# A change to a kernel

A Trainium2 kernel in raw Bass. Each change is traced through the code before it is run; then its result is given, and at the end why.

## The inputs

From the reference program:

~~~python
D_MODEL = 1024
BATCH = 1
SEQ = 2048
DEPTH = 1
PL_DIM = 256
MIX_WIDTH = D_MODEL
DIFF_WIDTH = MIX_WIDTH // 2
RWKV_WIDTH = MIX_WIDTH - DIFF_WIDTH
DIFF_HEAD_DIM = 64
DIFF_HEADS = DIFF_WIDTH // (2 * DIFF_HEAD_DIM)
RWKV_HEAD = 64
RWKV_HEADS = RWKV_WIDTH // RWKV_HEAD
D_DECAY_LORA = 64
D_AAA_LORA = 64
D_GATE_LORA = 160
IN_COLS = 3 * DIFF_WIDTH + 3 * RWKV_WIDTH
ROPE_THETA = 10000.0
Q_BLOCK = 128
NORM_EPS = 1e-6
SUBLN_EPS = 1e-5
GN_EPS = 64e-5
N_GROUPS = 4
EXPERTS_PER_GROUP = 8
N_EXPERTS = N_GROUPS * EXPERTS_PER_GROUP
TOP_K = 2
D_EXPERT = 512
MOE_BLOCK = 128
MAX_POS_OFFSET = 1024
kernel_name = "hymba_diffattn_rwkv7_hmoe_block"
~~~

The reference program's inputs, by name, type and shape:

~~~text
x: float32 [1, 2048, 1024]
p: float32 [1, 1, 2048, 256]
positions: int32 [1, 2048]
attn_norm_g: float32 [1, 1024]
w_in: float32 [1, 1024, 3072]
q_norm_g: float32 [1, 64]
k_norm_g: float32 [1, 64]
lambda_q1: float32 [1, 64]
lambda_k1: float32 [1, 64]
lambda_q2: float32 [1, 64]
lambda_k2: float32 [1, 64]
diff_out_g: float32 [1, 128]
mu_rkv: float32 [1, 3, 512]
mu_wag: float32 [1, 3, 1024]
w0: float32 [1, 512]
w_lora_a: float32 [1, 1024, 64]
w_lora_b: float32 [1, 64, 512]
a0: float32 [1, 512]
a_lora_a: float32 [1, 1024, 64]
a_lora_b: float32 [1, 64, 512]
g_lora_a: float32 [1, 1024, 160]
g_lora_b: float32 [1, 160, 512]
k_k: float32 [1, 512]
k_a: float32 [1, 512]
r_k: float32 [1, 8, 64]
gn_w: float32 [1, 512]
gn_b: float32 [1, 512]
w_out: float32 [1, 1024, 1024]
moe_norm_g: float32 [1, 1024]
w_group: float32 [1, 1024, 4]
w_expert_router: float32 [1, 4, 1024, 8]
w_gate: float32 [1, 32, 1024, 512]
w_up: float32 [1, 32, 1024, 512]
w_down: float32 [1, 32, 512, 1024]
w_pl: float32 [1, 256, 1024]
pl_norm_g: float32 [1, 1024]
pl_gate_norm_g: float32 [1, 1024]
w_pl_gate: float32 [1, 1024, 1024]
~~~

## The kernel

This version passes the check below. Parts that the changes do not touch are left out, as marked.

~~~python
import math
from contextlib import ExitStack, nullcontext
import numpy as np
import concourse.bass as bass
from concourse import mybir
F32 = mybir.dt.float32
I32 = mybir.dt.int32
BF16 = mybir.dt.bfloat16
U32 = mybir.dt.uint32
ALU = mybir.AluOpType
ACT = mybir.ActivationFunctionType
AX = mybir.AxisListType
P = 128
SEQ, D = 2048, 1024
TILES = SEQ // P
KD = D // P
# ... lines 17 to 25 left out
BANK = 512
# ... lines 27 to 33 left out
def phase_project(nc, t, ident):
    KP = KD // W_PIECES
    order = []
# ... lines 37 to 59 left out
    with ExitStack() as ctx:
        sb = lambda n, s, d=F32: ctx.enter_context(nc.sbuf_tensor(n, s, d))
        sems = []
        def sem(name):
            sems.append(t["semctx"].enter_context(nc.semaphore(name)))
            return sems[-1]
        ps = lambda n, s: ctx.enter_context(nc.psum_tensor(n, s, F32))
# ... lines 67 to 69 left out
        junk = sb("x_squares", [P, D], BF16)
# ... lines 71 to 82 left out
        ss = sb("sumsq", [P, 2]); rstd = sb("rstd", [P, 2])
# ... lines 84 to 93 left out
        pT = ps("p_hT", [P, 2, BANK]); pZ = ps("p_z", [P, BANKS, BANK]); pL = ps("p_l1", [P, BANK]); pLT = ps("p_l1T", [P, BANK])
# ... lines 95 to 101 left out
        ss_done = sem("A_ss"); rstd_done = sem("A_rstd"); hn_done = sem("A_hn")
# ... lines 103 to 120 left out
        def landing(n):
            room = (qsq, by_cos, by_sin, qkT) if n < 3 * W_PIECES else (x_sb[0], x_sb[1], hT[0], hT[1])
            room = room[n % W_PIECES][:]
            flat = room if len(room.shape) == 2 else room.rearrange("p a b -> p (a b)")
# ... lines 125 to 130 left out
        def _(sp):
# ... lines 132 to 148 left out
            def store(key):
                n, (name, i) = STAGED[key], key
                rows = slice(i * P, (i + 1) * P)
                if name == "v":
                    dst = t["v"][rows, :]
                elif name[0:2] in MIXED:
                    c = MIXED.index(name[0:2])
                    now = t["zn"] if name in MIXED else t["zr"][1:SEQ + 1, :]
                    dst = now[rows, c * BANK:(c + 1) * BANK]
                else:
                    dst = t["lo"][("w", "a", "g").index(name), rows, :]
                sp.wait_ge(staged[n % Z_STAGES], n // Z_STAGES + 1)
                sp.dma_start(dst, stage[n % Z_STAGES][:]).then_inc(out_dma[n % Z_STAGES], 16)
# ... lines 162 to 235 left out
        def _(pool):
# ... lines 237 to 243 left out
            def rsqrt(out, sums, mean):
                n = out.shape[1]
                pool.tensor_tensor(ms[:, 0:n], sums, pw[:, mean, 0:n], ALU.mult)
                pool.drain()
                pool.tensor_tensor(ms[:, 0:n], ms[:, 0:n], pw[:, 2, 0:n], ALU.add)
                pool.drain()
                return pool.tensor_tensor(out, ms[:, 0:n], pw[:, 3, 0:n], ALU.pow)
# ... lines 251 to 259 left out
        def _(act):
# ... lines 261 to 266 left out
            def square(i):
                act.wait_ge(x_in[i % 2], 16 * (i // 2 + 1))
                nc.scalar.activation(junk[:], x_sb[i % 2][:], ACT.Square, accum_out=ss[:, i % 2:i % 2 + 1]).then_inc(ss_done, 1)
# ... lines 270 to 350 left out
        def _(dve):
            def split(n):
                c, k = piece(n)
                dve.wait_ge(w_high, n + 1)
                part = lambda b: w_part(c, b)[:, k, :].bitcast(F32R)
# ... lines 356 to 366 left out
            def low(i):
                dve.wait_ge(h_high, i + 1)
                part = lambda k: hs[i % 3][:, k, :, :].bitcast(F32R)
# ... lines 370 to 463 left out
            def rotate(i):
# ... lines 465 to 473 left out
                flat = lambda x: x.rearrange("p g (h d) -> p (g h) d", h=2)
# ... lines 475 to 611 left out
def phase_attention(nc, t, ident, spent=()):
# ... lines 613 to 634 left out
    with ExitStack() as ctx:
        sb = lambda n, s, d=F32: ctx.enter_context(nc.sbuf_tensor(n, s, d))
        sem = lambda n: t["semctx"].enter_context(nc.semaphore(n))
        ps = lambda n, s: ctx.enter_context(nc.psum_tensor(n, s, F32))
# ... lines 639 to 664 left out
        def part(h, row):
# ... lines 666 to 762 left out
        def _(dve):
# ... lines 764 to 807 left out
            def combine(g, u):
                a, b = u * BANK, u * BANK + U[g][u]
                for j in range(CH[g]):
                    lo, hi = max(a, EDGE[g][j]), min(b, EDGE[g][j + 1])
                    if lo < hi:
                        p0, p1 = prob[g % 2][0][:, lo:hi], prob[g % 2][1][:, lo:hi]
                        last = nc.vector.scalar_tensor_tensor(p0, p1, kap[:, j:j + 1], p0, ALU.mult, ALU.add)
                last.then_inc(attn_done, 1)
# ... lines 816 to 906 left out
        self.sem, self.at = sem, {n: k + 1 for k, n in enumerate(names)}
# ... lines 908 to 943 left out
def phase_rwkv(nc, t, ident):
    with ExitStack() as ctx:
        sb = lambda n, s, d=F32: ctx.enter_context(nc.sbuf_tensor(n, s, d))
        sem = lambda n: t["semctx"].enter_context(nc.semaphore(n))
# ... lines 948 to 964 left out
        S = [two(f"c_S{k}", [P, 4, DH]) for k in range(2)]
# ... lines 966 to 969 left out
        ps = ctx.enter_context(nc.psum_tensor("p_ring", [P, 8, BANK], F32))
        z_in = [sem(f"C_z_in{k}") for k in range(2)]; g_in = [sem(f"C_g_in{k}") for k in range(2)]; par = sem("C_params"); o_out = sem("C_out")
        cs_p = sem("C_masks"); passed = sem("C_passed")
        PE = Events(sem("C_pe"), PE_JOBS); AC = Events(sem("C_act"), ACT_EV)
# ... lines 974 to 995 left out
        def _(sp):
# ... lines 997 to 1010 left out
            def store(i, k):
                p = slice(k * P // 2, (k + 1) * P // 2)
                sp.dma_start(t["mix"][(i - 1) * P + k * P // 2:(i - 1) * P + (k + 1) * P // 2, RW:2 * RW], yo[p, :]).then_inc(o_out, 16)
# ... lines 1014 to 1024 left out
            for i in range(TILES):
                more = i + 2 < TILES
# ... lines 1027 to 1489 left out
GROUPS, PER_GROUP = 4, 8
EXPERTS = GROUPS * PER_GROUP
DX = 512
KX = DX // P
BLOCKS = 2 * SEQ // P + EXPERTS
SLOTS = 3
DOWN_SLOTS = 2
# ... lines 1497 to 1500 left out
PL = 256
def first_pairs_last(eng, n, body):
    body(0, 0)
    body(1, 1)
    with eng.Fori(1, n // 2 - 1) as j:
        body(j * 2, 0)
        body(j * 2 + 1, 1)
    body(n - 2, 0)
    body(n - 1, 1)
def known(i):
    return i if isinstance(i, int) else None
# ... lines 1512 to 1515 left out
def load_matrix(sp, t, dst, name, e, landed):
    sp.dma_start(dst, t[name][bass.ds(e, 1)].rearrange("o (k p) n -> p (o k) n", p=P)).then_inc(landed, 16)
def split_high(nc, high, src):
    return nc.scalar.copy(high, src)
def split_low(nc, low, src, high):
    return nc.vector.tensor_tensor(low, src, high, ALU.subtract)
def matmul_split(nc, out, lhsT, rhs, steps, start=True, stop=True):
    for k in range(steps):
        for n, (a, b) in enumerate(PARTS):
            last = nc.tensor.matmul(out, lhsT(a, k), rhs(b, k), start=(start and k == 0 and n == 0),
                                    stop=(stop and k == steps - 1 and n == len(PARTS) - 1))
    return last
# ... lines 1528 to 1544 left out
def phase_out(nc, t, ident, logits, emb):
    with ExitStack() as ctx:
        sb = lambda n, s, d=F32: ctx.enter_context(nc.sbuf_tensor(n, s, d))
        sem = lambda n: t["semctx"].enter_context(nc.semaphore(n))
        w_sb = nc.alloc_sbuf_tensor_at("d_w_out", [P, KD, D], F32, offset=emb["at"]); w2 = [sb(f"d_w_out_part{k}", [P, KD, D], F32R) for k in range(2)]; wr = sb("d_w_router", [P, KD, GROUPS + EXPERTS]); gain = sb("d_gain", [P, D])
        mix = [sb(f"d_mix{s}", [P, D]) for s in range(2)]; x = [sb(f"d_x{s}", [P, D]) for s in range(2)]
# ... lines 1551 to 1557 stand in the diff
        s_w = [sem(f"D_w_out{h}") for h in range(2)]; w_high = sem("D_w_high"); w_low = sem("D_w_low"); s_par = sem("D_params")
        mix_in = [sem(f"D_mix_in{s}") for s in range(2)]; x_in = [sem(f"D_x_in{s}") for s in range(2)]
        mT_psum = sem("D_mixT_psum"); mT_a = sem("D_mixT_lo"); mT_d = sem("D_mixT_hi"); out_done = sem("D_out")
        x1_half = [sem(f"D_x1_half{h}") for h in range(2)]; x1_done = sem("D_x1"); ss_done = sem("D_ss"); rstd_done = sem("D_rstd"); h2_done = sem("D_h2"); h2_out = [sem(f"D_h2_store{s}") for s in range(2)]; x1_out = [sem(f"D_x1_store{s}") for s in range(2)]; zeroed = sem("D_zeros"); z_out = sem("D_zero_blocks")
        hT_psum = sem("D_h2T_psum"); hT_a = sem("D_h2T_lo"); hT_d = sem("D_h2T_hi"); lg_psum = sem("D_logits_psum"); lg_sb = sem("D_logits")
        passed = sem("D_passed")
        block = ctx.enter_context(nc.Block())
        @block.sync
        def _(sp):
            def load_mix(i, s):
                sp.dma_start(mix[s][:], t["mix"][bass.ds(i * P, P), :]).then_inc(mix_in[s], 16)
            def load_x(i, s):
                sp.dma_start(x[s][:], t["x"][bass.ds(i * P, P), :]).then_inc(x_in[s], 16)
# ... lines 1571 to 1583 left out
            def step(i, s):
                more = known(i) is None or i < TILES - 2
                if more:
                    sp.wait_ge(mT_psum, i + 1)
                    load_mix(i + 2, s)
                sp.dma_start(t["y"][bass.ds(i * 2 * P + BLOCKS // 2 * P, 2 * P), :].rearrange("(b p) n -> p b n", p=P),
                             zeros[:].unsqueeze(1).broadcast_to([P, 2, D])).then_inc(z_out, 16)
                sp.wait_ge(x1_done, i + 1)
                sp.dma_start(t["x1"][bass.ds(i * P, P), :], x1[s][:]).then_inc(x1_out[s], 16)
                if more:
                    load_x(i + 2, s)
                sp.wait_ge(h2_done, i + 1)
                sp.dma_start(t["h2"][bass.ds(i * P, P), :], h2[s][:]).then_inc(h2_out[s], 16)
                if known(i) == 1:
                    sp.wait_ge(w_low, 2)
                    sp.dma_start(w_pl[:], t["w_pl"].rearrange("(k p) n -> p k n", p=P)).then_inc(emb["in"], 16)
                    sp.dma_start(emb["p"][:], t["p"].rearrange("(t p) n -> p t n", p=P)).then_inc(emb["in"], 16)
# ... lines 1601 to 1607 left out
        def _(pool):
            pool.memset(zeros[:], 0.0).then_inc(zeroed, 1)
            rsqrt = Rsqrt(pool, sb, "d_rsqrt", sem("D_rsqrt"))
            def step(i, s):
                pool.wait_ge(ss_done, i + 1)
                pool.sem_inc(passed, 1)
                rsqrt(rstd[:, s:s + 1], ss[:, s:s + 1], i, rstd_done)
            first_pairs_last(pool, TILES, step)
        @block.scalar
        def _(act):
            def copy_mT(i, s):
                act.wait_ge(mT_psum, i + 1)
                split_high(nc, mixT[s][0][:].rearrange("p (a k) n -> p a (k n)", a=2), p_mT[:]).then_inc(mT_a, 1)
            def copy_hT(i):
                act.wait_ge(hT_psum, i + 1)
                nc.scalar.copy(h2T[:, 0:4, :], p_hT[:, 0, :].rearrange("p (k n) -> p k n", k=4)).then_inc(hT_a, 1)
            copy_mT(0, 0)
            for h in range(2):
                half = slice(h * BANK, (h + 1) * BANK)
                act.wait_ge(s_w[h], 16)
                split_high(nc, w2[0][:, :, half], w_sb[:, :, half]).then_inc(w_high, 1)
            def step(i, s):
                if known(i) != TILES - 1:
                    copy_mT(i + 1, 1 - s)
                if known(i) != 0:
                    copy_hT(i - 1)
                act.wait_ge(x1_done, i + 1)
                if known(i) is None or i >= 2:
                    act.wait_ge(h2_out[s], 8 * (i - s))
                    act.wait_ge(hT_psum, i - 1)
                nc.scalar.activation(h2[s][:], x1[s][:], ACT.Square, accum_out=ss[:, s:s + 1]).then_inc(ss_done, 1)
                if known(i) == TILES - 2:
                    act.wait_ge(emb["in"], 32)
                    split_high(nc, emb["w"][0][:], w_pl[:]).then_inc(emb["act"], 1)
# ... lines 1642 to 1644 left out
        def _(dve):
            def copy_mT(i, s):
                dve.wait_ge(mT_a, i + 1)
                flat = lambda k: mixT[s][k][:].rearrange("p (a k) n -> p a (k n)", a=2)
# ... lines 1649 to 1660 left out
            def step(i, s):
                if known(i) != TILES - 1:
                    copy_mT(i + 1, 1 - s)
                if known(i) != 0:
                    copy_hT(i - 1)
                dve.wait_ge(x_in[s], 8 * (i + 2 - s))
                if known(i) is None or i >= 2:
                    dve.wait_ge(x1_out[s], 8 * (i - s))
                for h in range(2):
                    dve.wait_ge(out_done, i * 2 + (h + 1))
                    half = slice(h * BANK, (h + 1) * BANK)
                    nc.vector.tensor_tensor(x1[s][:, half], p_o[:, h, :], x[s][:, half], ALU.add).then_inc(x1_half[h], 1)
                dve.wait_ge(x1_half[1], i + 1)
                dve.sem_inc(x1_done, 1)
                if known(i) != 0:
                    copy_logits(i - 1)
                dve.wait_ge(rstd_done, i + 1)
                if known(i) == 0:
                    dve.wait_ge(s_par, 16 * (2 + GROUPS))
                nc.vector.scalar_tensor_tensor(h2[s][:], x1[s][:], rstd[:, s:s + 1], gain[:], ALU.mult, ALU.mult).then_inc(h2_done, 1)
                if known(i) == TILES - 2:
                    dve.wait_ge(emb["act"], 1)
                    split_low(nc, emb["w"][1][:], w_pl[:], emb["w"][0][:]).then_inc(emb["low"], 1)
# ... lines 1684 to 1687 left out
        def _(pe):
# ... lines 1689 to 1699 left out
            def route(i):
                if known(i) == 0:
                    pe.wait_ge(s_par, 16 * (2 + GROUPS))
                pe.wait_ge(hT_a, i + 1)
                pe.wait_ge(hT_d, i + 1)
# ... lines 1705 to 1709 left out
            def step(i, s):
                pe.wait_ge(mT_a, i + 1)
                pe.wait_ge(mT_d, i + 1)
                for h in range(2):
                    if known(i) != 0:
                        pe.wait_ge(x1_half[h], i)
                    pe.wait_ge(w_low, h + 1)
                    matmul_split(nc, p_o[:, h, :], lambda part, k: mixT[s][part][:, k, :],
                                 lambda part, k: w2[part][:, k, h * BANK:(h + 1) * BANK], KD).then_inc(out_done, 1)
                    if h == 0 and known(i) != TILES - 1:
                        mix_transposes(i + 1, 1 - s)
                    if h == 0 and known(i) != 0:
                        h2_transposes(i - 1, 1 - s)
                if known(i) != 0:
                    route(i - 1)
# ... lines 1725 to 1733 left out
def phase_route(nc, t, logits, wts, dest, ids, tab, ends, order, wgu, wd, gu_in, dn_in, emb, ident):
    with ExitStack() as ctx:
        sb = lambda n, s, d=F32: ctx.enter_context(nc.sbuf_tensor(n, s, d))
        sem = lambda n: t["semctx"].enter_context(nc.semaphore(n))
# ... lines 1738 to 1741 left out
        gex = sb("r_group_exp", [P, TILES, GROUPS]); gsum = sb("r_group_sum", [P, TILES])
# ... lines 1743 to 1745 left out
        before = sb("r_before", [P, P]); ones = sb("r_ones", [P, P])
# ... lines 1747 to 1751 left out
        scratch = wgu[:, gu_slot(PRELOADED)].rearrange("p a k n -> p (a k n)").rearrange("p (k n) -> p k n", n=D)
        row_oh = scratch[:, 0:4, :].rearrange("p k n -> p (k n)").rearrange("p (a r) -> p a r", r=P)
        block_tok = scratch[:, 4:6, :].rearrange("p k n -> p (k n)").rearrange("p (a b) -> p a b", b=BLOCKS)
        past = scratch[0:1, 6:8, :].rearrange("p k n -> p (k n)").rearrange("p (b e) -> p b e", e=E); be = sb("r_block_expert", [1, BLOCKS]); be_i = sb("r_block_expert_i", [1, BLOCKS], I32)
        used = sb("r_used", [1, E]); bend1 = sb("r_bend1", [1, E]); turn = sb("r_turn", [1, E])
        order_f = sb("r_order_f", [1, E]); ends_f = sb("r_ends_f", [1, E])
        hit = scratch[0:1, 6, :].rearrange("p (r e) -> p r e", e=E); looked = scratch[0:1, 7, :].rearrange("p (r e) -> p r e", e=E)
# ... lines 1759 to 1765 stand in the diff
        block = ctx.enter_context(nc.Block())
        @block.sync
        def _(sp):
            for landed in gu_in + dn_in:
                sp.sem_inc(landed, 16)
            for e in range(PRELOADED):
                s = gu_slot(e)
                load_matrix(sp, t, wgu[:, s, 0], "w_gate", e, gu_in[s])
                load_matrix(sp, t, wgu[:, s, 1], "w_up", e, gu_in[s])
                load_matrix(sp, t, wd[:, e], "w_down", e, dn_in[e])
        @block.gpsimd
        def _(pool):
# ... lines 1778 to 1786 left out
            pool.sem_inc(s_c, 1)
            for i in range(TILES):
                s = i % 2
                flat = lambda k: pT[s][k][:].rearrange("p k n -> p (k n)")
                pool.wait_ge(emb["act"], PL_SPLIT[i])
                if i >= 2:
                    pool.wait_ge(emb["pe"], PL_DONE[i - 2])
                pool.tensor_tensor(flat(1), pT_raw[s][:], flat(0), ALU.subtract).then_inc(emb["low"], 1)
        @block.scalar
        def _(act):
            def turned(i):
                s = i % 2
                act.wait_ge(emb["pe"], PL_TURNED[i])
                if i >= 2:
                    act.wait_ge(emb["pe"], PL_DONE[i - 2])
                split_high(nc, pT[s][0][:].rearrange("p k n -> p (k n)"), p_pT[:, s, :])
                if i >= 2:
                    act.wait_ge(emb["low"], i)
                nc.scalar.copy(pT_raw[s][:], p_pT[:, s, :]).then_inc(emb["act"], 1)
            def stored(i):
                s = i % 2
# ... lines 1808 to 1829 stand in the diff
                s = i % 2
                pe.wait_ge(emb["in"], 32)
                if i >= 1:
                    pe.wait_ge(emb["act"], PL_SPLIT[i - 1])
                for k in range(PL // P):
                    last = nc.tensor.transpose(p_pT[:, s, k * P:(k + 1) * P], emb["p"][:, i, k * P:(k + 1) * P], ident[:])
                last.then_inc(emb["pe"], 1)
            def embed(i):
                s = i % 2
                pe.wait_ge(emb["low"], i + 2)
                if i >= 2:
                    pe.wait_ge(emb["act"], PL_COPIED[i - 2])
                for h in range(2):
                    last = matmul_split(nc, p_pl[:, s, h, :], lambda part, k: pT[s][part][:, k, :],
                                        lambda part, k: emb["w"][part][:, k, h * BANK:(h + 1) * BANK], PL // P)
                last.then_inc(emb["pe"], 1)
            def tiles(a, b):
                for i in range(a, b):
                    embed(i)
                    if i + 2 < TILES:
                        turn(i + 2)
            turn(0)
            turn(1)
            tiles(0, 4)
            pe.wait_ge(s_c, 1)
            pe.wait_ge(s_oh, 1)
            flat = both[:].rearrange("p t e -> p (t e)")
            nc.tensor.matmul(ps_t[:], ones[:], flat, start=True, stop=True)
            nc.tensor.matmul(ps_r[:], before[:], flat, start=True, stop=True).then_inc(s_rk, 1)
            tiles(4, 11)
            for a in range(2 * TILES):
                if a % 8 == 0:
# ... lines 1862 to 1868 stand in the diff
            tt = lambda o, a, b, op: v.tensor_tensor(o, a, b, op)
            v.memset(g8[:], LOW)
            dve.wait_ge(s_c, 1)
# ... lines 1872 to 1882 left out
            tt(gex[:], logits[:, :, 0:GROUPS], gmax[:, :, 0:1].broadcast_to(s4), ALU.subtract).then_inc(s_gm, 1)
# ... lines 1884 to 1894 left out
            for g in range(GROUPS):
                part = em[:, :, g * PER_GROUP:(g + 1) * PER_GROUP]
# ... lines 1897 to 1912 left out
            dve.wait_ge(s_ge, 1)
# ... lines 1914 to 1965 left out
            for k in range(2):
                part = block_tok[:, k * TILES:(k + 1) * TILES, :]
                tt(part, part, tok[:].unsqueeze(2).broadcast_to([P, TILES, BLOCKS]), ALU.mult)
            for q in range(4):
# ... lines 1970 to 1973 left out
                dve.sem_inc(s_ohs, 1)
# ... lines 1975 to 2019 left out
            v.tensor_copy(be_i[:], tab[:, 0, n])
# ... lines 2021 to 2027 left out
            v.scalar_tensor_tensor(tab[:, 0, n], tab[:, 0, n], -SLOTS, be_i[:], ALU.mult, ALU.add)
            v.tensor_scalar(loads, loads, 32, 16, ALU.mult, ALU.add)
            dve.drain()
# ... lines 2031 to 2037 stand in the diff
        ring = [sb(f"e_w_part{k}", [P, RING, GRAIN], F32R) for k in range(2)]
        idx = sb("e_idx", [P, 1], U32); x = sb("e_x", [P, D]); xT = [sb(f"e_xT{k}", [P, KD, P], F32R) for k in range(2)]
        sg = sb("e_silu", [P, DX]); h = sb("e_h", [P, DX]); hT = [sb(f"e_hT{k}", [P, KX, P], F32R) for k in range(2)]; y = sb("e_y", [P, D])
        ps = lambda n, s: ctx.enter_context(nc.psum_tensor(n, s, F32))
        p_xT = ps("pe_xT", [P, 2, BANK]); p_g = ps("pe_gate", [P, BANK]); p_u = ps("pe_up", [P, BANK])
        p_hT = ps("pe_hT", [P, BANK]); p_y = ps("pe_y", [P, 2, BANK])
        idx_ready = sem("E_idx"); x_in = sem("E_x_in"); xT_psum = sem("E_xT_psum"); xT_high = sem("E_xT_high"); xT_low = sem("E_xT_low")
# ... lines 2045 to 2048 left out
        passed = sem("E_passed"); passed_sp = sem("E_passed_sp"); gu_ready = sem("E_gate_up_ready"); dn_ready = sem("E_down_ready")
# ... lines 2050 to 2053 left out
        def _(sp):
            for turn in range(PRELOADED, EXPERTS):
                s, n = gu_slot(turn), turn // SLOTS
                e = sp.value_load(order[0:1, turn:turn + 1], min_val=0, max_val=EXPERTS - 1)
                if turn >= SLOTS:
                    a = EXPERTS + turn - SLOTS
                    grains = sp.value_load(ends[0:1, a:a + 1], min_val=1, max_val=8 * BLOCKS + 1)
                    sp.wait_ge(gu_in[s], gu_loads(turn - SLOTS) * 32 + 16)
                    sp.wait_ge(gu_low, grains)
                    sp.sem_inc(passed_sp, 1)
                load_matrix(sp, t, wgu[:, s, 0], "w_gate", e, gu_in[s])
                load_matrix(sp, t, wgu[:, s, 1], "w_up", e, gu_in[s])
                a = 2 * EXPERTS + turn - DOWN_SLOTS
                grains = sp.value_load(ends[0:1, a:a + 1], min_val=1, max_val=4 * BLOCKS + 1)
                sp.wait_ge(dn_in[turn % DOWN_SLOTS], turn // DOWN_SLOTS * 16 + 16)
                sp.wait_ge(dn_low, grains)
                sp.sem_inc(passed_sp, 1)
                load_matrix(sp, t, wd[:, turn % DOWN_SLOTS], "w_down", e, dn_in[turn % DOWN_SLOTS])
            last = 2 * EXPERTS - SLOTS
            grains = sp.value_load(ends[0:1, last:last + 1], min_val=1, max_val=8 * BLOCKS + 1)
            sp.wait_ge(gu_in[0], gu_loads(EXPERTS - SLOTS) * 32 + 16)
            sp.wait_ge(gu_low, grains)
# ... lines 2076 to 2081 stand in the diff
            for s in range(DOWN_SLOTS):
                sp.wait_ge(dn_in[s], EXPERTS // DOWN_SLOTS * 16 + 16)
            sp.wait_ge(s_plg, 32)
        def steps(eng, body, tail):
            last = eng.value_load(ends[0:1, EXPERTS - 1:EXPERTS], min_val=BLOCKS // 2 + 1, max_val=BLOCKS)
            for i in range(BLOCKS // 2):
                body(i)
            with eng.Fori(BLOCKS // 4, BLOCKS // 2) as j:
# ... lines 2090 to 2094 left out
        def _(pool):
            def gather(i):
                if known(i) != 0:
                    pool.wait_ge(xT_psum, i)
                    pool.sem_inc(passed, 1)
                pool.tensor_copy(idx[:], ids[:, bass.ds(i, 1)]).then_inc(idx_ready, 1)
                pool.wait_ge(idx_ready, i + 1)
                pool.sem_inc(passed, 1)
                pool.indirect_dma_start(x[:], None, t["h2"], bass.IndirectOffsetOnAxis(ap=idx[:], axis=0)).then_inc(x_in, 16)
            def loaded(i, loads, row, ready):
                for s, landed in enumerate(loads):
                    count = pool.value_load(tab[0:1, row + s, bass.ds(i, 1)], min_val=16, max_val=32 * EXPERTS)
                    pool.wait_ge(landed, count)
                    pool.sem_inc(passed, 1)
                pool.sem_inc(ready, 1)
# ... lines 2110 to 2113 left out
            def tail(i):
                pool.wait_ge(y_out, i * 16 + 16)
                pool.sem_inc(passed, 1)
                pool.wait_ge(x_in, i * 16 + 32)
                pool.sem_inc(passed, 1)
# ... lines 2119 to 2122 left out
        def _(act):
            def copy_xT(i):
# ... lines 2125 to 2127 left out
                split_high(nc, xT[0][:].rearrange("p (a k) n -> p a (k n)", a=2), p_xT[:]).then_inc(xT_high, 1)
            def copy_hT(i):
# ... lines 2130 to 2132 left out
                split_high(nc, hT[0][:].rearrange("p k n -> p (k n)"), p_hT[:]).then_inc(hT_high, 1)
# ... lines 2134 to 2137 left out
            def gate(i, slot):
                act.wait_ge(gu_ready, i + 1)
                for g in range(4):
# ... lines 2141 to 2144 left out
                    split_high(nc, ring[0][:, g, :], gate_grain(slot, g)).then_inc(gu_high, 1)
            def up(i, slot):
                for g in range(4):
                    act.wait_ge(gu_used, i * 8 + (g + 1))
                    split_high(nc, ring[0][:, g, :], gate_grain(slot, 4 + g)).then_inc(gu_high, 1)
            def down(i, slot, before, between=None):
                act.wait_ge(dn_ready, i + 1)
                for g in range(4):
                    before(g)
                    split_high(nc, ring[0][:, g, :], down_grain(slot, g)).then_inc(dn_high, 1)
# ... lines 2155 to 2193 left out
        def _(dve):
            def copy_xT(i):
                dve.wait_ge(xT_high, i + 1)
                flat = lambda k: xT[k][:].rearrange("p (a k) n -> p a (k n)", a=2)
                split_low(nc, flat(1), p_xT[:], flat(0)).then_inc(xT_low, 1)
            def copy_hT(i):
                dve.wait_ge(hT_high, i + 1)
                flat = lambda k: hT[k][:].rearrange("p k n -> p (k n)")
# ... lines 2202 to 2229 left out
            dve.sem_inc(gu_low, 1)
            dve.sem_inc(dn_low, 1)
# ... lines 2232 to 2283 left out
                h_transposes(i)
                down(i)
            x_transposes(0)
            steps(pe, body, tail)
# ... lines 2288 to 2298 stand in the diff
        sb = lambda n, s, d=F32: ctx.enter_context(nc.sbuf_tensor(n, s, d))
        sem = lambda n: t["semctx"].enter_context(nc.semaphore(n))
# ... lines 2301 to 2475 stand in the diff
        dram = lambda n, s, d=F32: nc.dram_tensor(n, s, d).ap()
        t = {name: ap[0] for name, ap in a.items()}
        t["p"] = t["p"][0]
        t["semctx"] = ctx
        t["v"] = dram("s_v", [SEQ, RW]); t["qT"] = dram("s_qT", [SEQ, RW]); t["kT"] = dram("s_kT", [SEQ, RW])
        t["zn"] = dram("s_zn", [SEQ, QKV]); t["zr"] = dram("s_zr", [SEQ + 1, QKV]); t["lo"] = dram("s_lora", [3, SEQ, RW]); t["mix"] = dram("s_mix", [SEQ, D])
        t["hT"] = dram("s_hT", [SEQ, 2 * D]); t["x1"] = dram("s_x1", [SEQ, D]); t["h2"] = dram("s_h2", [SEQ, D]); t["y"] = dram("s_y", [BLOCKS * P, D]); t["pl"] = dram("s_pl", [SEQ, D])
        ident = sb("ident", [P, P])
        phase_constants(nc, t, ident)
        with ExitStack() as early:
            t["semctx"] = early
            spent = phase_project(nc, t, ident)
            t["semctx"] = ctx
            phase_attention(nc, t, ident, spent)
        phase_rwkv(nc, t, ident)
        wts = sb("expert_weights", [P, TILES, 2]); dest = sb("expert_rows", [P, 2, TILES], U32)
        ids = sb("row_tokens", [P, BLOCKS + 1], U32); tab = sb("block_table", [1, 2 + SLOTS + DOWN_SLOTS, BLOCKS + 2], I32); ends = sb("turn_ends", [1, 3 * EXPERTS + 2], I32)
        order = sb("turn_experts", [1, EXPERTS], I32)
        gu_in = [ctx.enter_context(nc.semaphore(f"E_gate_up_in{s}")) for s in range(SLOTS)]
        dn_in = [ctx.enter_context(nc.semaphore(f"E_down_in{s}")) for s in range(DOWN_SLOTS)]
# ... lines 2496 to 2505 stand in the diff
                moe.enter_context(nc.sbuf_tensor("w_gate_up_slots_1_2", [P, SLOTS - 1, 2, KD, DX], F32))
# ... lines 2507 to 2514 stand in the diff
          "k_k", "k_a", "r_k", "gn_w", "gn_b", "w_out", "moe_norm_g", "w_group", "w_expert_router", "w_gate", "w_up", "w_down",
          "w_pl", "pl_norm_g", "pl_gate_norm_g", "w_pl_gate"]
def kernel(**inputs):
    import numpy as _np
# ... lines 2519 to 2530 left out
~~~

## The check

Each version is built for the chip and then run in the instruction-level simulator with its race detector on. The run must end, and the outputs must be finite and agree with the reference within bounds. A version can fail by a data race, a semaphore race, a deadlock, NaN or inf, wrong values, a read of memory that it has not written, or a refusal by the build. The simulator fills memory that was never written with NaN and refuses most reads of bytes that still belong to an earlier tile.

## Change 1, to the kernel above

~~~diff
--- before.py
+++ after.py
@@ -1551,7 +1551,7 @@
         mixT = [[sb(f"d_mixT{s}{k}", [P, KD, P], F32R) for k in range(2)] for s in range(2)]
         h2T = sb("d_h2T", [P, KD, P])
         h2 = [sb(f"d_h2{s}", [P, D]) for s in range(2)]; x1 = [sb(f"d_x1{s}", [P, D]) for s in range(2)]
-        w_pl = sb("d_w_pl", [P, PL // P, D])
+        w_pl = emb["pl"]
         zeros = sb("d_zeros", [P, D]); ss = sb("d_ss", [P, 2]); rstd = sb("d_rstd", [P, 2])
         ps = lambda n, s: ctx.enter_context(nc.psum_tensor(n, s, F32))
         p_mT = ps("pd_mixT", [P, 2, BANK]); p_o = ps("pd_out", [P, 2, BANK]); p_hT = ps("pd_h2T", [P, 2, BANK]); p_l = ps("pd_logits", [P, BANK])
@@ -1759,7 +1759,7 @@
         ps_i = ctx.enter_context(nc.psum_tensor("pr_ids", [P, BANK], F32))
         ps_r = ctx.enter_context(nc.psum_tensor("pr_rank", [P, BANK], F32)); ps_t = ctx.enter_context(nc.psum_tensor("pr_total", [P, BANK], F32))
         pT = [[sb(f"r_pT{s}{k}", [P, PL // P, P], F32R) for k in range(2)] for s in range(2)]
-        pT_raw = [sb(f"r_pT_raw{s}", [P, PL]) for s in range(2)]; pl_st = [sb(f"r_pl{s}", [P, D]) for s in range(2)]
+        pT_raw = [sb(f"r_pT_raw{s}", [P, PL]) for s in range(2)]; pl_st = [emb["pl"][:, s, :] for s in range(2)]
         p_pT = ctx.enter_context(nc.psum_tensor("pr_pT", [P, 2, PL], F32)); p_pl = ctx.enter_context(nc.psum_tensor("pr_pl", [P, 2, 2, BANK], F32))
         s_c = sem("R_consts"); s_gm = sem("R_group_max"); s_ge = sem("R_group_exp"); s_d = sem("R_diff"); s_de = sem("R_diff_exp")
         s_oh = sem("R_onehots"); s_rk = sem("R_ranks"); s_ohs = sem("R_row_onehots"); s_ids = sem("R_ids")
@@ -1808,22 +1808,21 @@
                 act.wait_ge(emb["pe"], PL_DONE[i])
                 if i >= 2:
                     act.wait_ge(emb["out"][s], 16 * (i // 2))
-                nc.scalar.copy(pl_st[s][:].rearrange("p (h n) -> p h n", h=2), p_pl[:, s]).then_inc(emb["act"], 1)
+                nc.scalar.copy(pl_st[s].rearrange("p (h n) -> p h n", h=2), p_pl[:, s]).then_inc(emb["act"], 1)
                 act.wait_ge(emb["act"], PL_COPIED[i])
-                act.dma_start(t["pl"][i * P:(i + 1) * P, :], pl_st[s][:]).then_inc(emb["out"][s], 16)
+                act.dma_start(t["pl"][i * P:(i + 1) * P, :], pl_st[s]).then_inc(emb["out"][s], 16)
             turned(0)
             turned(1)
-            act.wait_ge(s_gm, 1)
-            nc.scalar.activation(gex[:], gex[:], ACT.Exp).then_inc(s_ge, 1)
             for i in range(TILES):
                 stored(i)
                 if i + 2 < TILES:
                     turned(i + 2)
                 if i == 0:
+                    act.wait_ge(s_gm, 1)
+                    nc.scalar.activation(gex[:], gex[:], ACT.Exp).then_inc(s_ge, 1)
+                if i == 1:
                     act.wait_ge(s_d, 1)
                     nc.scalar.activation(diff[:], diff[:], ACT.Exp).then_inc(s_de, 1)
-            for s in range(2):
-                act.wait_ge(emb["out"][s], 16 * (TILES // 2))
         @block.tensor
         def _(pe):
             def turn(i):
@@ -1862,7 +1861,7 @@
                     pe.wait_ge(s_ohs, a // 8 + 1)
                 last = nc.tensor.matmul(ps_i[:, 0:BLOCKS], row_oh[:, a, :], block_tok[:, a, :], start=(a == 0), stop=(a == 2 * TILES - 1))
             last.then_inc(s_ids, 1)
-            tiles(11, TILES)
+            tiles(9, TILES)
         @block.vector
         def _(dve):
             v = nc.vector
@@ -2031,7 +2030,7 @@
             dve.wait_ge(s_ids, 1)
             v.tensor_copy(ids[:, 0:BLOCKS], ps_i[:, 0:BLOCKS])
             dve.drain()
-def phase_experts(nc, t, ident, ids, tab, ends, order, wgu, wd, gu_in, dn_in, w_plg, fin):
+def phase_experts(nc, t, ident, ids, tab, ends, order, wgu, wd, gu_in, dn_in, w_plg, fin, pl_out):
     with ExitStack() as ctx:
         sb = lambda n, s, d=F32: ctx.enter_context(nc.sbuf_tensor(n, s, d))
         sem = lambda n: t["semctx"].enter_context(nc.semaphore(n))
@@ -2076,6 +2075,8 @@
             sp.sem_inc(passed_sp, 1)
             for half in range(2):
                 sp.dma_start(w_plg[:, half], t["w_pl_gate"][:, half * BANK:(half + 1) * BANK].rearrange("(k p) n -> p k n", p=P)).then_inc(s_plg, 16)
+            for s in range(2):
+                sp.wait_ge(pl_out[s], 16 * (TILES // 2))
             final_loads(sp, t, fin)
             for s in range(1, SLOTS):
                 sp.wait_ge(gu_in[s], gu_loads(EXPERTS - SLOTS + s) * 32 + 16)
@@ -2288,11 +2289,11 @@
 def final_inputs(nc, t):
     sb = lambda n, s: t["semctx"].enter_context(nc.sbuf_tensor(n, s, F32, side="right"))
     sem = lambda n: t["semctx"].enter_context(nc.semaphore(n))
-    return {"pl": [sb(f"f_pl_raw{s}", [P, D]) for s in range(2)], "x1": sb("f_x10", [P, D]),
+    return {"pl": sb("f_pl_raw", [P, 2, D]), "x1": sb("f_x10", [P, D]),
             "pl_in": [sem(f"F_pl_in{s}") for s in range(2)], "x1_in": sem("F_x1_in0")}
 def final_loads(sp, t, fin):
     for s in range(2):
-        sp.dma_start(fin["pl"][s][:], t["pl"][s * P:(s + 1) * P, :]).then_inc(fin["pl_in"][s], 16)
+        sp.dma_start(fin["pl"][:, s, :], t["pl"][s * P:(s + 1) * P, :]).then_inc(fin["pl_in"][s], 16)
     sp.dma_start(fin["x1"][:], t["x1"][0:P, :]).then_inc(fin["x1_in"], 16)
 def phase_final(nc, t, ident, wq, wts, dest, fin):
     with ExitStack() as ctx:
@@ -2301,175 +2302,195 @@
         g_gain = sb("f_gate_gain", [P, D]); p_gain = sb("f_pl_gain", [P, D])
         idx = [[sb(f"f_idx{s}{k}", [P, 1], U32) for k in range(2)] for s in range(2)]
         y = [[sb(f"f_y{s}{k}", [P, D]) for k in range(2)] for s in range(2)]
-        raw_pl = fin["pl"]
-        x1 = [fin["x1"], sb("f_x11", [P, D])]; x2 = [sb(f"f_x2{s}", [P, D]) for s in range(2)]; hg = sb("f_hg", [P, D]); hgT = [sb(f"f_hgT{k}", [P, KD, P], F32R) for k in range(2)]
+        raw_pl = fin["pl"]; x1 = [fin["x1"], sb("f_x11", [P, D])]
+        x2 = [sb(f"f_x2{q}", [P, D]) for q in range(3)]; hg = sb("f_hg", [P, D]); hgT = [[sb(f"f_hgT{s}{k}", [P, KD, P], F32R) for k in range(2)] for s in range(2)]
         wq2 = [sb(f"f_w_gate{k}", [P, KD, D], F32R) for k in range(2)]
-        junk = sb("f_junk", [P, D]); junk2 = sb("f_junk2", [P, D], mybir.dt.bfloat16); gate = sb("f_gate", [P, D]); pl = [sb(f"f_pl{s}", [P, D]) for s in range(2)]; out = [sb(f"f_out{s}", [P, D]) for s in range(2)]
+        junk = sb("f_junk", [P, D], mybir.dt.bfloat16); gate = sb("f_gate", [P, D]); pl = [sb(f"f_pl{s}", [P, D]) for s in range(2)]; out = [sb(f"f_out{s}", [P, D]) for s in range(2)]
         ss = sb("f_ss", [P, 2]); rstd = sb("f_rstd", [P, 2]); pss = sb("f_pl_ss", [P, 2]); prstd = sb("f_pl_rstd", [P, 2])
         ps = lambda n, s: ctx.enter_context(nc.psum_tensor(n, s, F32))
-        p_hT = ps("pf_hgT", [P, 2, BANK]); p_g = ps("pf_gate", [P, 2, BANK])
+        p_hT = ps("pf_hgT", [P, 2, BANK]); p_g = [ps(f"pf_gate{s}", [P, 2, BANK]) for s in range(2)]
         x1_in = [fin["x1_in"], sem("F_x1_in1")]; s_par = [sem(f"F_gain{k}") for k in range(2)]; pl_in = fin["pl_in"]
-        y_in = [sem(f"F_y_in{s}") for s in range(2)]; part = sem("F_x2_part"); x2_done = sem("F_x2"); ss_done = sem("F_ss"); rstd_done = sem("F_rstd"); hg_done = sem("F_hg")
+        y_in = [sem(f"F_y_in{s}") for s in range(2)]; x2_done = sem("F_x2"); ss_done = sem("F_ss"); rstd_done = sem("F_rstd"); hg_done = sem("F_hg")
         hT_psum = sem("F_hgT_psum"); hT_a = sem("F_hgT_lo"); hT_d = sem("F_hgT_hi"); w_high = sem("F_w_high"); w_low = sem("F_w_low")
         g_psum = sem("F_gate_psum"); gate_done = sem("F_gate"); pss_done = sem("F_pl_ss"); prstd_done = sem("F_pl_rstd")
         pl_read = sem("F_pl_read"); out_done = sem("F_out_ready"); stored = [sem(f"F_store{s}") for s in range(2)]; idx_ready = sem("F_idx"); passed = sem("F_passed")
         block = ctx.enter_context(nc.Block())
         @block.sync
         def _(sp):
-            def load_pl(i, s):
-                sp.dma_start(raw_pl[s][:], t["pl"][bass.ds(i * P, P), :]).then_inc(pl_in[s], 16)
-            def load_x1(i, s):
-                sp.dma_start(x1[s][:], t["x1"][bass.ds(i * P, P), :]).then_inc(x1_in[s], 16)
+            def load_x1(i):
+                sp.dma_start(x1[i % 2][:], t["x1"][i * P:(i + 1) * P, :]).then_inc(x1_in[i % 2], 16)
+            def load_pl(i):
+                sp.dma_start(raw_pl[:, i % 2, :], t["pl"][i * P:(i + 1) * P, :]).then_inc(pl_in[i % 2], 16)
+            def store(i):
+                sp.wait_ge(out_done, i + 1)
+                sp.dma_start(t["out"][i * P:(i + 1) * P, :], out[i % 2][:]).then_inc(stored[i % 2], 16)
             sp.dma_start(g_gain[:], t["pl_gate_norm_g"].partition_broadcast(P)).then_inc(s_par[0], 16)
-            load_x1(1, 1)
+            load_x1(1)
             sp.dma_start(p_gain[:], t["pl_norm_g"].partition_broadcast(P)).then_inc(s_par[1], 16)
-            def step(i, s):
-                if known(i) is None or i < TILES - 2:
-                    sp.wait_ge(x2_done, i + 1)
-                    load_x1(i + 2, s)
+            for i in range(2):
+                sp.wait_ge(x2_done, i + 1)
+                load_x1(i + 2)
+            for i in range(TILES):
+                if i >= 1:
+                    store(i - 1)
+                if i + 4 < TILES:
+                    sp.wait_ge(x2_done, i + 3)
+                    load_x1(i + 4)
+                if i + 2 < TILES:
                     sp.wait_ge(pl_read, i + 1)
-                    load_pl(i + 2, s)
-                sp.wait_ge(out_done, i + 1)
-                sp.dma_start(t["out"][bass.ds(i * P, P), :], out[s][:]).then_inc(stored[s], 16)
-            first_pairs_last(sp, TILES, step)
+                    load_pl(i + 2)
+            store(TILES - 1)
             for s in range(2):
                 sp.wait_ge(stored[s], 16 * (TILES // 2))
         @block.gpsimd
         def _(pool):
             rsqrt = Rsqrt(pool, sb, "f_rsqrt", sem("F_rsqrt"))
             rsqrt_pl = Rsqrt(pool, sb, "f_rsqrt_pl", sem("F_rsqrt_pl"))
-            def gather(i, s):
-                if known(i) is None or i >= 2:
+            def gather(i):
+                s = i % 2
+                if i >= 2:
                     pool.wait_ge(x2_done, i - 1)
-                pool.sem_inc(passed, 1)
                 for k in range(2):
-                    pool.tensor_copy(idx[s][k][:], dest[:, k, bass.ds(i, 1)]).then_inc(idx_ready, 1)
+                    pool.tensor_copy(idx[s][k][:], dest[:, k, i:i + 1]).then_inc(idx_ready, 1)
                 pool.wait_ge(idx_ready, i * 2 + 2)
                 pool.sem_inc(passed, 1)
                 for k in range(2):
                     pool.indirect_dma_start(y[s][k][:], None, t["y"], bass.IndirectOffsetOnAxis(ap=idx[s][k][:], axis=0)).then_inc(y_in[s], 16)
-            def norm(i, s):
+            def norm(i):
                 pool.wait_ge(ss_done, i + 1)
                 pool.sem_inc(passed, 1)
-                rsqrt(rstd[:, s:s + 1], ss[:, s:s + 1], i, rstd_done)
-            def norm_pl(i, s):
+                rsqrt(rstd[:, i % 2:i % 2 + 1], ss[:, i % 2:i % 2 + 1], i, rstd_done)
+            def norm_pl(i):
                 pool.wait_ge(pss_done, i + 1)
                 pool.sem_inc(passed, 1)
-                rsqrt_pl(prstd[:, s:s + 1], pss[:, s:s + 1], i, prstd_done)
-            gather(0, 0)
-            gather(1, 1)
-            norm_pl(0, 0)
-            norm(0, 0)
-            def step(i, s, more=True):
-                if more:
-                    gather(i + 2, s)
-                if known(i) != TILES - 1:
-                    norm(i + 1, 1 - s)
-                    norm_pl(i + 1, 1 - s)
-            with pool.Fori(0, TILES // 2 - 1) as j:
-                step(j * 2, 0)
-                step(j * 2 + 1, 1)
-            step(TILES - 2, 0, False)
-            step(TILES - 1, 1, False)
+                rsqrt_pl(prstd[:, i % 2:i % 2 + 1], pss[:, i % 2:i % 2 + 1], i, prstd_done)
+            gather(0)
+            gather(1)
+            norm_pl(0)
+            norm(0)
+            gather(2)
+            norm(1)
+            gather(3)
+            for i in range(TILES):
+                if i + 2 < TILES:
+                    norm(i + 2)
+                if i + 4 < TILES:
+                    gather(i + 4)
+                if i + 1 < TILES:
+                    norm_pl(i + 1)
         @block.scalar
         def _(act):
-            def square(i, s):
+            def square(i):
                 act.wait_ge(ss_done, i)
                 act.wait_ge(x2_done, i + 1)
-                nc.scalar.activation(junk[:], x2[s][:], ACT.Square, accum_out=ss[:, s:s + 1]).then_inc(ss_done, 1)
+                nc.scalar.activation(junk[:], x2[i % 3][:], ACT.Square, accum_out=ss[:, i % 2:i % 2 + 1]).then_inc(ss_done, 1)
             def copy_hT(i):
                 act.wait_ge(hT_psum, i + 1)
-                split_high(nc, hgT[0][:].rearrange("p (a k) n -> p a (k n)", a=2), p_hT[:]).then_inc(hT_a, 1)
-            def square_pl(i, s):
-                act.wait_ge(pl_in[s], 8 * (i + 2 - s))
+                if i >= 2:
+                    act.wait_ge(g_psum, i - 1)
+                split_high(nc, hgT[i % 2][0][:].rearrange("p (a k) n -> p a (k n)", a=2), p_hT[:]).then_inc(hT_a, 1)
+            def square_pl(i):
+                act.wait_ge(pl_in[i % 2], 16 * (i // 2 + 1))
                 act.wait_ge(pss_done, i)
-                nc.scalar.activation(junk2[:], raw_pl[s][:], ACT.Square,
-                                     accum_out=pss[:, s:s + 1]).then_inc(pss_done, 1)
+                act.wait_ge(ss_done, min(i + 2, TILES))
+                nc.scalar.activation(junk[:], raw_pl[:, i % 2, :], ACT.Square, accum_out=pss[:, i % 2:i % 2 + 1]).then_inc(pss_done, 1)
+            def open_gate(i):
+                act.wait_ge(g_psum, i + 1)
+                act.wait_ge(out_done, i)
+                nc.scalar.activation(gate[:].rearrange("p (a n) -> p a n", a=2), p_g[i % 2][:], ACT.Sigmoid).then_inc(gate_done, 1)
             for h in range(2):
                 half = slice(h * BANK, (h + 1) * BANK)
                 split_high(nc, wq2[0][:, :, half], wq[:, h]).then_inc(w_high, 1)
-            square_pl(0, 0)
-            square(0, 0)
+            square(0)
             copy_hT(0)
-            def step(i, s):
-                if known(i) != TILES - 1:
-                    square(i + 1, 1 - s)
-                act.wait_ge(g_psum, i + 1)
-                act.wait_ge(out_done, i)
-                nc.scalar.activation(gate[:].rearrange("p (a n) -> p a n", a=2), p_g[:], ACT.Sigmoid).then_inc(gate_done, 1)
-                if known(i) != TILES - 1:
+            square(1)
+            square_pl(0)
+            for i in range(TILES):
+                if i >= 1:
+                    open_gate(i - 1)
+                if i + 1 < TILES:
                     copy_hT(i + 1)
-                    square_pl(i + 1, 1 - s)
-            first_pairs_last(act, TILES, step)
+                if i + 2 < TILES:
+                    square(i + 2)
+                if i + 1 < TILES:
+                    square_pl(i + 1)
+            open_gate(TILES - 1)
         @block.vector
         def _(dve):
-            def combine(i, s):
-                dve.wait_ge(y_in[s], 16 * (i + 2 - s))
-                dve.wait_ge(x1_in[s], 8 * (i + 2 - s))
-                if known(i) is None or i >= 2:
-                    dve.wait_ge(out_done, i - 1)
-                nc.vector.scalar_tensor_tensor(x2[s][:], y[s][0][:], wts[:, bass.ds(i, 1), 0], x1[s][:], ALU.mult, ALU.add)
+            def combine(i):
+                s, q = i % 2, i % 3
+                dve.wait_ge(y_in[s], 32 * (i // 2 + 1))
+                dve.wait_ge(x1_in[s], 16 * (i // 2 + 1))
+                if i >= 3:
+                    dve.wait_ge(out_done, i - 2)
+                nc.vector.scalar_tensor_tensor(x2[q][:], y[s][0][:], wts[:, i:i + 1, 0], x1[s][:], ALU.mult, ALU.add)
                 dve.drain()
-                nc.vector.scalar_tensor_tensor(x2[s][:], y[s][1][:], wts[:, bass.ds(i, 1), 1], x2[s][:], ALU.mult, ALU.add).then_inc(x2_done, 1)
-            def make_hg(i, s):
+                nc.vector.scalar_tensor_tensor(x2[q][:], y[s][1][:], wts[:, i:i + 1, 1], x2[q][:], ALU.mult, ALU.add).then_inc(x2_done, 1)
+            def make_hg(i):
                 dve.wait_ge(rstd_done, i + 1)
                 dve.wait_ge(hT_psum, i)
                 dve.wait_ge(x2_done, i + 1)
-                nc.vector.scalar_tensor_tensor(hg[:], x2[s][:], rstd[:, s:s + 1], g_gain[:], ALU.mult, ALU.mult).then_inc(hg_done, 1)
+                nc.vector.scalar_tensor_tensor(hg[:], x2[i % 3][:], rstd[:, i % 2:i % 2 + 1], g_gain[:], ALU.mult, ALU.mult).then_inc(hg_done, 1)
             def copy_hT(i):
                 dve.wait_ge(hT_a, i + 1)
-                flat = lambda k: hgT[k][:].rearrange("p (a k) n -> p a (k n)", a=2)
+                flat = lambda k: hgT[i % 2][k][:].rearrange("p (a k) n -> p a (k n)", a=2)
                 split_low(nc, flat(1), p_hT[:], flat(0)).then_inc(hT_d, 1)
-            def norm_pl(i, s):
+            def norm_pl(i):
                 dve.wait_ge(prstd_done, i + 1)
-                nc.vector.scalar_tensor_tensor(pl[s][:], raw_pl[s][:], prstd[:, s:s + 1], p_gain[:], ALU.mult, ALU.mult).then_inc(pl_read, 1)
-            def finish(i, s):
+                if i >= 2:
+                    dve.wait_ge(out_done, i - 1)
+                nc.vector.scalar_tensor_tensor(pl[i % 2][:], raw_pl[:, i % 2, :], prstd[:, i % 2:i % 2 + 1], p_gain[:], ALU.mult, ALU.mult).then_inc(pl_read, 1)
+            def finish(i):
+                s = i % 2
                 dve.wait_ge(gate_done, i + 1)
                 dve.wait_ge(pl_read, i + 1)
                 nc.vector.tensor_tensor(pl[s][:], pl[s][:], gate[:], ALU.mult)
                 dve.drain()
-                if known(i) is None or i >= 2:
-                    dve.wait_ge(stored[s], 8 * (i - s))
-                nc.vector.tensor_tensor(out[s][:], pl[s][:], x2[s][:], ALU.add).then_inc(out_done, 1)
+                if i >= 2:
+                    dve.wait_ge(stored[s], 16 * (i // 2))
+                nc.vector.tensor_tensor(out[s][:], pl[s][:], x2[i % 3][:], ALU.add).then_inc(out_done, 1)
             for h in range(2):
                 half = slice(h * BANK, (h + 1) * BANK)
                 dve.wait_ge(w_high, h + 1)
                 split_low(nc, wq2[1][:, :, half], wq[:, h], wq2[0][:, :, half]).then_inc(w_low, 1)
-            combine(0, 0)
+            combine(0)
             dve.wait_ge(s_par[0], 16)
-            make_hg(0, 0)
+            make_hg(0)
+            combine(1)
             copy_hT(0)
             dve.wait_ge(s_par[1], 16)
-            def step(i, s):
-                if known(i) != 0:
-                    finish(i - 1, 1 - s)
-                if known(i) != TILES - 1:
-                    combine(i + 1, 1 - s)
-                norm_pl(i, s)
-                if known(i) != TILES - 1:
-                    make_hg(i + 1, 1 - s)
+            for i in range(TILES):
+                if i + 1 < TILES:
+                    make_hg(i + 1)
+                if i >= 1:
+                    finish(i - 1)
+                if i + 2 < TILES:
+                    combine(i + 2)
+                norm_pl(i)
+                if i + 1 < TILES:
                     copy_hT(i + 1)
-            first_pairs_last(dve, TILES, step)
-            finish(TILES - 1, 1)
+            finish(TILES - 1)
         @block.tensor
         def _(pe):
             def hg_transposes(i):
                 pe.wait_ge(hg_done, i + 1)
+                pe.wait_ge(hT_d, i)
                 for k in range(KD):
                     last = nc.tensor.transpose(p_hT[:, k // 4, (k % 4) * P:(k % 4 + 1) * P], hg[:, k * P:(k + 1) * P], ident[:])
                 last.then_inc(hT_psum, 1)
             hg_transposes(0)
-            def step(i, s):
+            for i in range(TILES):
                 pe.wait_ge(hT_d, i + 1)
-                pe.wait_ge(gate_done, i)
+                if i >= 2:
+                    pe.wait_ge(gate_done, i - 1)
                 for h in range(2):
-                    pe.wait_ge(w_low, h + 1)
-                    last = matmul_split(nc, p_g[:, h, :], lambda part, k: hgT[part][:, k, :],
+                    if i == 0:
+                        pe.wait_ge(w_low, h + 1)
+                    last = matmul_split(nc, p_g[i % 2][:, h, :], lambda part, k: hgT[i % 2][part][:, k, :],
                                         lambda part, k: wq2[part][:, k, h * BANK:(h + 1) * BANK], KD)
+                    if h == 0 and i + 1 < TILES:
+                        hg_transposes(i + 1)
                 last.then_inc(g_psum, 1)
-                if known(i) != TILES - 1:
-                    hg_transposes(i + 1)
-            first_pairs_last(pe, TILES, step)
 def block_kernel(nc, a):
     with ExitStack() as ctx:
         sb = lambda n, s, d=F32: ctx.enter_context(nc.sbuf_tensor(n, s, d))
@@ -2496,10 +2517,12 @@
         slots_at = -(-nc.sbuf_base // 32) * 32
         w_plg = sb("w_pl_gate_sb", [P, 2, KD, BANK])
         with ExitStack() as moe:
+            fin = final_inputs(nc, t)
             with nc.sbuf_tensor("router_logits", [P, TILES, GROUPS + EXPERTS], F32, side="right") as logits, ExitStack() as moe_r:
                 emb = {"w": [moe_r.enter_context(nc.sbuf_tensor(f"r_w_pl_part{k}", [P, PL // P, D], F32R, side="right")) for k in range(2)],
                        "p": moe_r.enter_context(nc.sbuf_tensor("r_p", [P, TILES, PL], F32, side="right"))}
                 emb["at"] = nc.sbuf_top
+                emb["pl"] = fin["pl"]
                 emb["in"], emb["pe"], emb["act"], emb["low"] = (ctx.enter_context(nc.semaphore(f"R_pl_{n}")) for n in ("in", "pe", "act", "low"))
                 emb["out"] = [ctx.enter_context(nc.semaphore(f"R_pl_out{k}")) for k in range(2)]
                 phase_out(nc, t, ident, logits, emb)
@@ -2507,8 +2530,7 @@
                 wgu = nc.alloc_sbuf_tensor_at("w_gate_up_sb", [P, SLOTS, 2, KD, DX], F32, offset=slots_at)
                 wd = moe.enter_context(nc.sbuf_tensor("w_down_sb", [P, DOWN_SLOTS, KX, D], F32))
                 phase_route(nc, t, logits, wts, dest, ids, tab, ends, order, wgu, wd, gu_in, dn_in, emb, ident)
-            fin = final_inputs(nc, t)
-            phase_experts(nc, t, ident, ids, tab, ends, order, wgu, wd, gu_in, dn_in, w_plg, fin)
+            phase_experts(nc, t, ident, ids, tab, ends, order, wgu, wd, gu_in, dn_in, w_plg, fin, emb["out"])
         phase_final(nc, t, ident, w_plg, wts, dest, fin)
 INPUTS = ["x", "p", "positions", "attn_norm_g", "w_in", "q_norm_g", "k_norm_g", "lambda_q1", "lambda_k1", "lambda_q2", "lambda_k2",
           "diff_out_g", "mu_rkv", "mu_wag", "w0", "w_lora_a", "w_lora_b", "a0", "a_lora_a", "a_lora_b", "g_lora_a", "g_lora_b",
~~~

### Trace

1. Hunks in diff order.
- 1551: `w_pl` becomes `emb["pl"]`, the [P,2,D] buffer `f_pl_raw`.
- 1759: `pl_st` becomes two [P,D] views of that buffer.
- 1808: `stored` uses the views. The group Exp moves inside i == 0 and the diff Exp to i == 1. ACT's final waits on `emb["out"]` go.
- 1862: `tiles(11, TILES)` becomes `tiles(9, TILES)`. It touches `p_pT`, `p_pl`, `pT` and `emb["pe"]`.
- 2031, 2076: experts take `pl_out`, and SP waits for it before `final_loads`.
- 2288: `fin["pl"]` becomes one tensor.
- 2301: `phase_final` is unrolled, with three x2 slots, two hgT sets, two gate PSUM tensors and one bf16 junk.
- 2496, 2507: `fin` is allocated earlier, before the router logits.

2. Sharing of `f_pl_raw`. Does `stored(0)` overwrite `w_pl` while `split_low` still reads it? PE `embed(0)` waits `emb["low"] >= 2`. The first of those increments is DVE's `split_low(... w_pl ...)`, and the other is Pool's for tile 0. `stored(0)` waits for `PL_DONE[0]`, which follows `embed(0)`. Those lines order the overwrite after both reads of `w_pl`.

3. Can the reload in `final_loads` overtake the output stores from the same buffer? Each parity does 8 stores of 16, which makes 128. SP waits `pl_out[s] >= 16 * 8` for both s before the loads. That closes both the DRAM read and the SBUF overwrite.

4. Moved Exps on ACT. `stored(0)` needs PE's `embed(0)`, which needs `emb["low"]` and `turned(0)`. PE runs `tiles(0, 4)` before it waits for `s_oh`, so `stored(0)` and `stored(1)` never depend on DVE's one-hots. After `stored(0)` and `turned(2)`, ACT waits for `s_gm`, which DVE raises after `s_c`. Pool issues `s_c` ahead of its loop. No cycle shows in the printed lines. `s_d` one trip later has the same form.

5. The PE call list in phase_route. The printed lines above the changed one are unchanged: `turn(0)`, `turn(1)`, `tiles(0, 4)`, the count matmuls, `tiles(4, 11)`, then 32 id matmuls. The call after them now starts at 9. Is 9 or 10 embedded twice? `tiles(4, 11)` covers 4 to 10, so `embed(9)`, `turn(11)`, `embed(10)` and `turn(12)` each run a second time.

6. `emb["pe"]` values by hand. Turns 0 and 1 give 1 and 2. Then embed i gives 3+2i, and turn(i+2) gives 4+2i. After `tiles(4, 11)`, embed(10) has given 23 and turn(12) 24. The second embed(9) gives 25, turn(11) 26, embed(10) 27, turn(12) 28, embed(11) 29 and turn(13) 30. In the unrepeated order 25 is embed(11) and 26 is turn(13). The definitions of `PL_DONE` and `PL_TURNED` are left out. The single-pass order of the passing code implies `PL_DONE[11]` = 25 and `PL_TURNED[13]` = 26.

7. Do PE's own waits hold the repeats back? The second `embed(9)` waits `emb["low"] >= 11` and `PL_COPIED[7]`. Both were met during the first pass. It reads both parts of `pT[1]`. The first `turn(12)` waited for `PL_SPLIT[11]`, so ACT had already written the high part for tile 11. Pool's low part for tile 11 brings `emb["low"]` to 13, and PE has waited only for 12, through embed(10). Pool is released by `PL_SPLIT[11]` and writes `pT[1][1]`, while PE may read it. The id matmuls in between wait for DVE's `s_ohs`, and no printed line makes that depend on this Pool write. Access pair one is unordered.

8. PSUM side. `p_pT` is [P,2,256] fp32, 2 KiB per partition, so both slots lie in one bank. This is why `turn(i)` waits for `PL_SPLIT[i - 1]`. The second `turn(11)` waits only for `PL_SPLIT[10]`, already met. ACT's `turned(12)`, released at 24, may still be reading slot 0 of that bank. The long DVE stage probably lets ACT finish first, though no semaphore says so.

9. Following the repeat with timing. At 25 ACT starts `stored(11)`, a 1024-column copy from `p_pl[:, 1]`, then goes on to `turned(13)`, released at 26. PE meanwhile issues the second embed(10), then the second `turn(12)`, whose wait `PL_SPLIT[11]` is long met. It writes the bank that `turned(13)` reads. Next, `embed(11)` waits `emb["low"] >= 13` and `PL_COPIED[9]` only, and it writes `p_pl[:, 1]`, the slot `stored(11)` reads. The wait intended to protect that copy is `PL_COPIED[11]`, taken only by embed(13). The Trainium skill's PSUM page states that a TensorE write and a ScalarE read in one bank and quadrant at once raise an error and are not arbitrated. Pairs two and three are races here, whatever the data.

10. Values, were these accesses to go unreported. The second embed(9) multiplies `pT[1]`, which by then holds tile 11, so `stored(11)` could come out right. At 26, however, `turned(13)` copies `p_pT` slot 1, which holds input tile 11 from the repeated `turn(11)`. Tile 13 would then carry tile 11's embedding. Wrong values sit behind the race.

11. Could it hang instead? The highest `emb["low"]` wanted is 17, at embed(15), and DVE's 1 with Pool's 16 gives 17. ACT's thresholds are reached early, never late. No hang follows.

12. phase_final, briefly. `x2` slot i%3 is rewritten by `combine(i)` after `out_done >= i - 2`, the finish of tile i-3. `hgT[i%2]` is rewritten after `g_psum >= i - 1`, the matmuls of tile i-2. `p_g[i%2]` waits `gate_done >= i - 1`. `hg` is rewritten after `hT_psum >= i`. `p_hT` waits `hT_d >= i`, and DVE's own wait on `hT_a` puts ACT's read before that. `load_x1(i + 4)` waits `x2_done >= i + 3`, combine of i+2, which has the same parity. `junk` is shared on ACT alone, with `ss_done` and `pss_done` waits around its uses: `square(2)` at i=0 follows `square_pl(0)` with waits on `ss_done` and `x2_done`, none on `pss_done`. Both write junk on one in-order engine, and nothing reads it; whether issue order alone is enough is not settled here.

13. Space. `f_pl_raw` (8 KiB) and `f_x10` (4 KiB) now live through phase_out, replacing `d_w_pl` (8 KiB), so growth there is 4 KiB. In phase_route they replace the two `r_pl` buffers (8 KiB). The full totals cannot be formed from the printed lines.

14. Weighing. The repeated tiles run on every execution, and the waits they carry were all spent in the first pass. The unordered accesses on `pT[1][1]`, the `p_pT` bank and `p_pl[:, 1]` come in phase_route, before any wrong output could be compared. The forecast is a data race, with wrong values for tile 13 as the runner-up.

Verdict before the run: it fails with a data race (chance of passing: 3 in 100).

### Result

The version failed with a data race.

~~~text
RaceCondition: Single-core race (core 0)
READ(r_pT11) without proper synchronization with prior op WRITE(r_pT11) which is Pool instruction #816, but this READ is only synchronized with Pool instructions through #815.
Prior Instruction I-24756 :  PL TensorTensor wait:S[R_pl_pe]>=21 out=[dt.float32r@r_pT11_set:[[256, 128], [1, 256]]] in=[dt.float32@r_pT_raw1_set:[[256, 128], [1, 256]], dt.float32r@r_pT10_set:[[256, 128], [1, 256]]] op=AluOpType.subtract  update:S[R_pl_low]++1
Current Instruction I-25178 :  PE Matmult out=[dt.float32@pr_pl_set+1024:[[2048, 128], [1, 512]]] in=[dt.float32r@r_w_pl_part0_set:[[2048, 128], [1, 512]], dt.float32r@r_pT11_set:[[256, 128], [1, 128]]] start_tensor_calc=False stop_tensor_calc=False tile_size=(128, 128) tile_position=(0, 0) 
~~~

## Trying a fix

Steps 5 and 7 found this: PE's repeated `embed(9)` reads `r_pT11`, while Pool #816 is tile 11's subtract, released at `R_pl_pe` 21. Ending the earlier range at 9 keeps the changed call. Behind it, `phase_final` closes a wait cycle and leaves `junk` writes unordered; both are mended too.

~~~diff
--- before.py
+++ after.py
@@ -1856,5 +1856,5 @@
             nc.tensor.matmul(ps_t[:], ones[:], flat, start=True, stop=True)
             nc.tensor.matmul(ps_r[:], before[:], flat, start=True, stop=True).then_inc(s_rk, 1)
-            tiles(4, 11)
+            tiles(4, 9)
             for a in range(2 * TILES):
                 if a % 8 == 0:
@@ -2367,9 +2367,9 @@
             gather(0)
             gather(1)
-            norm_pl(0)
             norm(0)
             gather(2)
             norm(1)
             gather(3)
+            norm_pl(0)
             for i in range(TILES):
                 if i + 2 < TILES:
@@ -2383,4 +2383,5 @@
             def square(i):
                 act.wait_ge(ss_done, i)
+                act.wait_ge(pss_done, max(i - 1, 0))
                 act.wait_ge(x2_done, i + 1)
                 nc.scalar.activation(junk[:], x2[i % 3][:], ACT.Square, accum_out=ss[:, i % 2:i % 2 + 1]).then_inc(ss_done, 1)
~~~

Each tile is embedded once, so the counts fit again. Pool's `norm_pl(0)` needed `square_pl(0)`, behind `copy_hT(0)`, which needs `make_hg(0)` and so Pool's later `norm(0)`; moved behind `gather(3)`, it no longer blocks. Before `square(i)`, ACT has issued i-1 `square_pl` calls, so its new wait is reachable. The risk is another hidden fault in the unrolled final phase or the left-out helpers. Chance of passing: 82 in 100.

The patched version passed the check.

The pass fits one embedding per tile; the deadlock and the `junk` order were never run alone, so no run shows that either mend was needed, and the patched version was not run on a chip. The patch cures the reported fault. The forecast's "i-1 `square_pl` calls" fails for `square(0)`, which has none before it; `max` covers that. The `PL_` values rest on left-out lines. Embeds 9 and 10 no longer precede the id matmuls, and `square` may now wait more than needed.

## Why change 1 failed

The message and the code give the rule: a read and a write of the same bytes on two engines need waits that order one of them before the other. Pool's wait for 21 covered only the first `embed(9)`, and the second took no wait that covered Pool's write. In the kernel before the change the two range calls met at 11, so each tile was embedded once, and tile 11's `embed` waited for 13 on `emb["low"]`, which counts Pool's write.

A chip would be harmed too (not run). The repeats shift `emb["pe"]`, so ACT takes 26, 28 and 30 for turns 13, 14 and 15, while those counts are raised by the turns of tiles 11, 12 and 13.

The trace in hindsight. The trace's forecast was right; steps 5 to 7 decided it and hold.

Step 11 is false: "No hang follows". In `phase_final` Pool waited in `norm_pl(0)` for a square that ACT issues only after `copy_hT(0)`, which in turn needs Pool's later `norm(0)`. By the code the cycle is certain, though no run reached it. Step 12 passed over it. Before the change, ACT issued `square_pl(0)` first, so the same Pool order could not block. The patched version moves the Pool call and does not have the cycle.

Step 12's close on `junk` rests on issue order alone; no run tested whether that is enough, and the patched version adds a wait there. Steps 6 to 9 infer the left-out `PL_` tables; the message's 21 confirms `PL_DONE[9]`. The pairs in steps 8 and 9 vanish with the repeats.

To carry over. When a loop is split into several range calls and one bound moves, check that the ranges still meet exactly, and recount each shared semaphore from the first repeated or missing trip. When prologue calls on several engines are reordered, follow the waits of each engine's first calls for a cycle.
